# A change to a kernel

A Trainium2 kernel in raw Bass. Each change is traced through the code before it is run; then its result is given, and at the end why.

## The inputs

From the reference program:

~~~python
D_MODEL = 1024
BATCH = 1
SEQ = 1024
DEPTH = 1
N_META = 16
RMS_EPS = 1e-6
MASK_VALUE = -1e30
LB_FLOOR = 1e-30
S5_WIDTH = D_MODEL // 4
S5_GROUP_CH = 16
S5_GROUPS = S5_WIDTH // S5_GROUP_CH
S5_STATE = 64
S5_DT_MIN = 1e-3
S5_DT_MAX = 1e-1
HGRN_WIDTH = D_MODEL // 4
HGRN_HEADS = 4
HGRN_HEAD_DIM = HGRN_WIDTH // HGRN_HEADS
HGRN_CHUNK = 64
ATTN_WIDTH = D_MODEL // 2
ATTN_HEADS = 4
ATTN_V_DIM = ATTN_WIDTH // ATTN_HEADS
ATTN_QK_DIM = ATTN_V_DIM // 2
ATTN_BLOCK = 128
ROPE_THETA = 10000.0
MIX_WIDTH = S5_WIDTH + HGRN_WIDTH + ATTN_WIDTH
IN_SECTION_WIDTHS = (S5_WIDTH, HGRN_WIDTH, HGRN_WIDTH, HGRN_WIDTH, HGRN_WIDTH, ATTN_WIDTH, ATTN_WIDTH, ATTN_WIDTH)
IN_WIDTH = sum(IN_SECTION_WIDTHS)
MOE_GROUPS = 4
MOE_EXPERTS_PER_GROUP = 4
MOE_EXPERTS = MOE_GROUPS * MOE_EXPERTS_PER_GROUP
MOE_TOP_K = 2
MOE_FF = 512
kernel_name = 'hymba_s5_hgrn2_diffattn_hmoe'
~~~

The reference program's inputs, by name, type and shape:

~~~text
x: float32 [1, 1024, 1024]
meta_tokens: float32 [16, 1024]
norm_mix_g: float32 [1, 1024]
w_in: float32 [1, 1024, 2816]
s5_lambda_re: float32 [1, 16, 64]
s5_lambda_im: float32 [1, 16, 64]
s5_log_dt: float32 [1, 16]
s5_b_re: float32 [1, 16, 64, 16]
s5_b_im: float32 [1, 16, 64, 16]
s5_c_re: float32 [1, 16, 16, 64]
s5_c_im: float32 [1, 16, 16, 64]
s5_d: float32 [1, 256]
s5_w_glu: float32 [1, 256, 512]
hgrn_lower_bounds: float32 [1, 256]
hgrn_norm_g: float32 [1, 64]
diff_lambda_q1: float32 [1, 64]
diff_lambda_k1: float32 [1, 64]
diff_lambda_q2: float32 [1, 64]
diff_lambda_k2: float32 [1, 64]
diff_subln_g: float32 [1, 128]
w_out: float32 [1, 1024, 1024]
norm_ffn_g: float32 [1, 1024]
moe_w_group: float32 [1, 1024, 4]
moe_b_group: float32 [1, 4]
moe_w_expert: float32 [1, 1024, 16]
moe_b_expert: float32 [1, 16]
moe_w_gate: float32 [1, 16, 1024, 512]
moe_w_up: float32 [1, 16, 1024, 512]
moe_w_down: float32 [1, 16, 512, 1024]
final_norm_g: float32 [1024]
~~~

## The kernel

This version passes the check below. Parts that the changes do not touch are left out, as marked.

~~~python
from contextlib import ExitStack
import numpy as np
import concourse.bass as bass
from concourse import mybir
F32 = mybir.dt.float32
F32R = mybir.dt.float32r
BF16 = mybir.dt.bfloat16
I32 = mybir.dt.int32
ACT = mybir.ActivationFunctionType
ALU = mybir.AluOpType
AX = mybir.AxisListType
P = 128
D = 1024
KD = D // P
META = 16
X = 1024
L = META + X
NT = X // P
EPS = 1e-6
# ... lines 20 to 28 left out
NG, NPG, NE, FF = 4, 4, 16, 512
SLOTS = X * 2
NB = (SLOTS + NE * (P - 1)) // P
LEAST = SLOTS // P
NB += NB % 2
C_ID, C_MASK, C_TRI, C_ONES, C_HM = 0, 128, 256, 384, 512
# ... lines 35 to 39 left out
P_GMIX, P_S5, P_D, P_LB, P_LAM = 0, 8, 56, 58, 60
# ... lines 41 to 45 left out
RING = 4
# ... lines 47 to 85 left out
def build(nc, a, out):
    ctx = ExitStack()
    with ctx:
        def sem(name):
            return ctx.enter_context(nc.semaphore(name))
        con = ctx.enter_context(nc.sbuf_tensor("con", [P, C_END], F32))
        par = ctx.enter_context(nc.sbuf_tensor("par", [P, P_END], F32))
        sml = ctx.enter_context(nc.sbuf_tensor("sml", [P, 604], F32))
# ... lines 94 to 101 left out
        ps = ctx.enter_context(nc.psum_tensor("ps", [P, 8, 512], F32))
# ... lines 103 to 110 left out
        ident = con[:, C_ID:C_ID + P]
# ... lines 112 to 168 left out
        def pool_project(pool, link):
            for h in range(2 * NS):
                pool_lower(pool, h)
                if h == 4:
                    pool.wait_ge(up_stored, 32)
                    nc.gpsimd.memset(TO, 0.0).then_inc(pool_filled, 1)
                if h == 17:
# ... lines 176 to 178 left out
                    nc.gpsimd.memset(RM[:, META::HC], 0.0).then_inc(pool_filled, 1)
                    nc.gpsimd.memset(QE0, 0.0).then_inc(pool_filled, 1)
        def slot_of(h):
            return 3 if h == 3 else (h - (h > 3)) % 3
        def pool_lower(pool, h):
            i = slot_of(h)
            pool.wait_ge(whi_ready, h + 1)
            nc.gpsimd.tensor_tensor(WLO[i], RAW[i], WHI[i].bitcast(F32), ALU.subtract).then_inc(wlo_ready, 1)
# ... lines 187 to 198 left out
        def sp_project(sp):
            for t in range(9):
# ... lines 201 to 205 left out
                if t == 0:
                    sp.dma_start(GAIN, a["norm_mix_g"].to_broadcast([P, D])).then_inc(params_loaded, 16)
# ... lines 208 to 219 left out
            sp.dma_start(GN, a["hgrn_norm_g"].to_broadcast([P, 64])).then_inc(params_loaded, 16)
# ... lines 221 to 246 left out
        def act_higher(act, h):
            i = slot_of(h)
            act.wait_ge(raw_loaded[i], 16 * sum(slot_of(x) == i for x in range(h + 1)))
            nc.scalar.copy(WHI[i], RAW[i]).then_inc(whi_ready, 1)
# ... lines 251 to 331 left out
        def dve_norm(dve, link, t):
            R = rows(t)
            dve.wait_ge(ssq_ready, t + 1)
            nc.vector.tensor_scalar(VAR[0:R, t:t + 1], SSQ[0:R, t:t + 1], 1.0 / D, EPS, ALU.mult, ALU.add).then_inc(var_ready, 1)
# ... lines 336 to 338 left out
        def dve_lower(dve, t):
            lo, hi = cols(t)
            for j in range(2):
                dve.wait_ge(xhi_ready, 2 * t + j + 1)
                nc.vector.tensor_tensor(XLO[:, 4 * j:4 * j + 4, lo:hi], ps[:, 6 + j, 0:4 * (hi - lo)].rearrange("p (k t) -> p k t", k=4),
                                        XHI[:, 4 * j:4 * j + 4, lo:hi].bitcast(F32), ALU.subtract).then_inc(xlo_ready, 1)
# ... lines 345 to 484 left out
        def take(*shape):
            nonlocal oS
            v = view(oS, *shape)
            oS += int(np.prod(shape))
            return v
# ... lines 490 to 520 left out
        pool_filled, to_loaded, up_stored, us_loaded = sem("pool_filled"), sem("to_loaded"), sem("up_stored"), sem("us_loaded")
# ... lines 522 to 524 left out
        late_loaded = sem("late_loaded")
# ... lines 526 to 536 left out
        def sp_s5_toeplitz(sp):
            sp.wait_ge(pool_filled, 1)
# ... lines 539 to 564 left out
        def act_s5_y(act, b):
# ... lines 566 to 568 left out
            nc.scalar.copy(YO[:, 4 * (b % 2):4 * (b % 2) + 4, :], ps[:, 6 + b % 2, :].rearrange("p (g n) -> p g n", g=4)).then_inc(y_copied, 1)
# ... lines 570 to 639 left out
        def dve_s5_maps(dve, link):
# ... lines 641 to 663 left out
            tt(GB, G3, H3, ALU.subtract).then_inc(g_ready, 1)
# ... lines 665 to 841 left out
        def sp_hgrn(sp):
            sp.dma_start(GS, a["subln_g"].to_broadcast([P, P])).then_inc(gains_loaded, 16)
# ... lines 844 to 852 left out
            sp.dma_start(WGLU, a["w_glu"].rearrange("(k p) n -> p k n", p=P)).then_inc(late_loaded, 16)
# ... lines 854 to 862 left out
        def pool_hgrn(pool, link):
            pool.wait_ge(proj_done, NJ)
            nc.gpsimd.memset(QE1, 0.0).then_inc(pool_filled, 1)
# ... lines 866 to 932 left out
        def act_outputs(act, hp):
            for h in range(2):
                act.wait_ge(o_done, 8 * hp + 7 + h)
                nc.scalar.copy(OH[:, :, P * hp + 64 * h:P * hp + 64 * h + 64], ps[:, 4 + h, :].rearrange("p (t v) -> p t v", t=NT)).then_inc(o_copied, 1)
# ... lines 937 to 942 left out
        def act_turned_outputs(act, hp):
            for h in range(2):
                act.wait_ge(ot_done, 2 * hp + h + 1)
                nc.scalar.copy(mix(2 + hp)[:, 512 * h:512 * h + 512], ps[:, 6 + h, :]).then_inc(hgrn_done, 1)
        def dve_hgrn_bounds(dve, link):
            tt, ts = nc.vector.tensor_tensor, nc.vector.tensor_scalar
            lb = par[:, P_LB:P_LB + 2]
            tt(LBD, lb, lb, ALU.subtract).then_inc(lb_dve, 1)
# ... lines 951 to 957 left out
        def dve_gates(dve, link):
# ... lines 959 to 975 left out
            dve.wait_ge(pool_filled, 2)
# ... lines 977 to 980 left out
        def dve_hgrn_first(dve, link):
# ... lines 982 to 992 left out
            dve.wait_ge(pool_filled, 3)
# ... lines 994 to 998 left out
        def dve_hgrn(dve, link):
            tt, ts, stt = nc.vector.tensor_tensor, nc.vector.tensor_scalar, nc.vector.scalar_tensor_tensor
            dve.wait_ge(proj_done, NJ)
            dve.wait_ge(pool_filled, 4)
# ... lines 1003 to 1048 left out
        def dve_gated_outputs(dve, link, hp):
# ... lines 1050 to 1053 left out
            ts(OMS[hp], OMS[hp], 1.0 / 64, EPS, ALU.mult, ALU.add).then_inc(oms_ready, 1)
# ... lines 1055 to 1069 left out
        def dve_level_step(dve, u, k):
# ... lines 1071 to 1097 left out
            tt(de[:, :, h:], cu[:, :, h:], ref, ALU.subtract).then_inc(d_ready, 1)
# ... lines 1099 to 1156 left out
        def pe_glu(pe, n):
            m, h = (2, 3, 0, 1)[n // 2], n % 2
            if n == 0:
                pe.wait_ge(late_loaded, 16)
# ... lines 1161 to 1170 left out
        def scores(pe, j):
# ... lines 1172 to 1177 left out
            for q_, lv in enumerate(LEVELS):
# ... lines 1179 to 1222 left out
        PR_ = [take(2, L) for _ in range(2)]
        AT = [take(9, P) for _ in range(2)]
        OA = take(2, 512)
        OSQA = take(512)
        assert oS <= oC + 2 * KD * FF
# ... lines 1228 to 1234 stand in the diff
        NMX, SUM, R0, R1, RW = (sml[:, 390 + 4 * i:394 + 4 * i] for i in range(5))
        ASS, HALF, ARS = sml[:, 412:416], sml[:, 416:420], sml[:, 420:424]
        SS2, VA2, SD2, RS2 = (sml[:, 8 * i:8 * i + 8] for i in range(4))
        BR = sml[:, 430:450]
        H1 = view(oV, NT, D)
        xn_d = nc.dram_tensor("xn_d", (X, D), F32, kind="Internal").ap()
        h1_d = nc.dram_tensor("h1_d", (X + P, D), F32, kind="Internal").ap()
        prd_ready, lam_sum, lame_ready, nlam_ready = (
            sem(n) for n in ("prd_ready", "lam_sum", "lame_ready", "nlam_ready"))
        qk_done, max_ready, exp_done, a_ready, ring_ready, ring_free = (
            sem(n) for n in ("qk_done", "max_ready", "exp_done", "a_ready", "ring_ready", "ring_free"))
        asq_ready, ams_ready, oa_ready = sem("asq_ready"), sem("ams_ready"), sem("oa_ready")
        ffn_loaded, xb_loaded = sem("ffn_loaded"), [sem("xb_loaded0"), sem("xb_loaded1")]
        out_done, h1_ready, ss2_ready, va2_ready, sd2_ready, rs2_ready, xn2_ready = (
            sem(n) for n in ("out_done", "h1_ready", "ss2_ready", "va2_ready", "sd2_ready", "rs2_ready", "xn2_ready"))
        xn2_stored, h1_stored = [sem("xn2_stored0"), sem("xn2_stored1")], [sem("h1_stored0"), sem("h1_stored1")]
        NJOB = 4 * NT
        NSTEP = NJOB + 9
        def tile_of(p):
            return NT - 1 - p
        def groups(i):
# ... lines 1256 to 1262 stand in the diff
            ring += [("o", n, None) for n in range(NJOB) if step_of("o", n) == step]
# ... lines 1264 to 1270 stand in the diff
            sp.dma_start(WO, a["w_out"].rearrange("(k p) n -> p k n", p=P)).then_inc(late_loaded, 16)
            sp.wait_ge(s5_done, 4)
            sp.dma_start(GF, a["norm_ffn_g"].to_broadcast([P, D])).then_inc(ffn_loaded, 16)
            sp.dma_start(WRT, a["w_router"].rearrange("(k p) n -> p k n", p=P)).then_inc(ffn_loaded, 16)
            sp.dma_start(BR, a["b_router"].to_broadcast([P, 20])).then_inc(ffn_loaded, 16)
# ... lines 1276 to 1278 left out
            for p in range(NT):
                rows_ = slice(P * tile_of(p), P * tile_of(p) + P)
                if p == NT - 1:
                    sp.wait_ge(ring_free, mix_at[NT - 1])
                    for i, w in enumerate(("w_gate", "w_up")):
                        sp.dma_start(WGU[:, 0:KD, i], a[w][0].rearrange("(k p) n -> p k n", p=P)).then_inc(first_loaded, 16)
                sp.wait_ge(h1_ready, p + 1)
                sp.dma_start(h1_d[rows_, :], H1R[:, p % 2]).then_inc(h1_stored[p % 2], 16)
                sp.wait_ge(xn2_ready, p + 1)
                sp.dma_start(xn_d[rows_, :], XN2[:, p % 2]).then_inc(xn2_stored[p % 2], 16)
                if p + 2 < NT:
                    sp.wait_ge(h1_stored[p % 2], 16 * (p // 2 + 1))
                    sp.wait_ge(ring_free, xt_at[p])
                    sp_residual(sp, p + 2)
        def sp_residual(sp, p):
            sp.dma_start(H1R[:, p % 2], a["x"][P * tile_of(p):P * tile_of(p) + P, :]).then_inc(xb_loaded[p % 2], 16)
        def pool_attention(pool, link):
            link(nc.gpsimd.memset(HALF, -0.5))
# ... lines 1297 to 1303 stand in the diff
                    link(nc.gpsimd.tensor_tensor(ARS, ASS, HALF, ALU.pow))
                    o = OA[:, p % 2].rearrange("p (h v) -> p h v", h=4)
                    link(nc.gpsimd.tensor_tensor(o, o, ARS.unsqueeze(2).to_broadcast([P, 4, P]), ALU.mult))
                    nc.gpsimd.tensor_tensor(o, o, GS8.unsqueeze(1).to_broadcast([P, 4, P]), ALU.mult).then_inc(oa_ready, 1)
                if p >= 1:
                    s = slice(tile_of(p - 1), tile_of(p - 1) + 1)
                    pool.wait_ge(ss2_ready, p)
                    link(nc.gpsimd.tensor_scalar(VA2[:, s], SS2[:, s], 1.0 / D, EPS, ALU.mult, ALU.add))
                    nc.gpsimd.tensor_tensor(RS2[:, s], VA2[:, s], HALF[:, 0:1], ALU.pow).then_inc(rs2_ready, 1)
        def dve_lambda(dve, link):
            dve.wait_ge(lame_ready, 1)
            link(nc.vector.tensor_tensor(NLAM, LAME[:, 1:2], LAME[:, 0:1], ALU.subtract))
# ... lines 1316 to 1342 left out
        def dve_maximum(dve, n, c):
# ... lines 1344 to 1346 left out
            nc.vector.tensor_reduce(NMX[:, 2 * (n % 2) + c:2 * (n % 2) + c + 1], logits(c)[:, KEY0:KEY0 + keys_of(n)], AX.X, ALU.max,
                                    negate=True).then_inc(max_ready, 1)
        def dve_combine(dve, link, j):
# ... lines 1350 to 1353 left out
            if j >= 2:
                dve.wait_ge(ring_free, out_at[j - 2])
# ... lines 1356 to 1359 left out
        def dve_means(dve, link, p):
# ... lines 1361 to 1364 left out
            nc.vector.tensor_scalar(ASS, ASS, 1.0 / P, EPS, ALU.mult, ALU.add).then_inc(ams_ready, 1)
        def dve_residual(dve, p):
            dve.wait_ge(out_done, p + 1)
            dve.wait_ge(xb_loaded[p % 2], 16 * (p // 2 + 1))
# ... lines 1369 to 1372 left out
        def dve_normed(dve, p):
# ... lines 1374 to 1379 left out
            nc.vector.scalar_tensor_tensor(XN2[:, p % 2], H1R[:, p % 2], RS2[:, tile_of(p):tile_of(p) + 1], GF, ALU.mult, ALU.mult).then_inc(xn2_ready, 1)
        def act_attention(act, link):
# ... lines 1382 to 1384 left out
            for n in range(NSTEP):
                if n < NJOB:
                    nk = keys_of(n)
                    while r < len(ring) and ring[r][0] == "t" and step_of(*ring[r][:2]) <= n:
                        act_ring(act, link, r)
                        r += 1
                    for c in range(2):
                        act.wait_ge(max_ready, 2 * n + c + 1)
                        if n >= 2:
                            act.wait_ge(a_ready, n - 1)
                            act.wait_ge(ring_ready, at_ready[n - 2])
# ... lines 1396 to 1401 left out
                while r < len(ring) and step_of(*ring[r][:2]) <= n:
# ... lines 1403 to 1406 left out
            assert r == len(ring)
        def act_square(act, p):
# ... lines 1409 to 1411 left out
            nc.scalar.activation(XN2[:, p % 2], H1R[:, p % 2], ACT.Square,
                                 accum_out=SS2[:, tile_of(p):tile_of(p) + 1]).then_inc(ss2_ready, 1)
        def act_ring(act, link, r):
            kind, n, g = ring[r]
# ... lines 1416 to 1418 left out
            if kind == "t":
                x = [v for v in g if v != "meta"]
                ins = None
                if x:
                    ins = nc.scalar.copy(AT[n % 2][:, x[0]:x[-1] + 1], b[:, 0:P * len(x)].rearrange("p (k q) -> p k q", q=P))
                if "meta" in g:
                    ins = nc.scalar.copy(AT[n % 2][0:META, 8], b[0:META, P * len(x):P * len(x) + P])
                ins.then_inc(ring_free, 1)
            elif kind == "o":
                p, h = n // 4, n % 4
                if h == 0 and p >= 2:
                    act.wait_ge(ring_ready, mix_at[p - 2])
                f(OA[:, p % 2, P * h:P * h + P], b[:, 0:P], ACT.Identity, scale=R1[:, 2 * (n % 2):2 * (n % 2) + 1]).then_inc(ring_free, 1)
                if h == 3:
                    act.wait_ge(ring_free, r + 1)
                    if p:
                        act.wait_ge(ams_ready, p)
                    f(OSQA, OA[:, p % 2], ACT.Square).then_inc(asq_ready, 1)
            elif kind == "m":
                t = tile_of(n)
# ... lines 1439 to 1444 stand in the diff
            for n in range(4, 8):
                pe_glu(pe, n)
            pe.wait_ge(o_copied, 4)
            pe_logits(pe, 0)
# ... lines 1449 to 1455 left out
            for n in range(NSTEP):
                if 0 < n < NJOB:
                    pe_logits(pe, n)
                while r < len(ring) and step_of(*ring[r][:2]) <= n:
# ... lines 1460 to 1481 left out
        def pe_ring(pe, r):
            kind, n, g = ring[r]
            if r >= 2:
                pe.wait_ge(ring_free, r - 1)
            b = slot(r)
            if kind == "t":
                pe.wait_ge(a_ready, n + 1)
                A = PR_[n % 2][:, 0]
                for j, v in enumerate(g):
                    if v == "meta":
                        mm = nc.tensor.transpose(b[0:META, P * j:P * j + P], A[:, 0:META], ident)
                    else:
                        mm = nc.tensor.transpose(b[:, P * j:P * j + P], A[:, META + P * v:META + P * v + P], ident)
            elif kind == "o":
                h = n % 4
                pe.wait_ge(ring_free, at_ready[n])
# ... lines 1498 to 1501 left out
            elif kind == "m":
                pe.wait_ge(oa_ready, n + 1)
                for j, h in enumerate(g):
                    mm = nc.tensor.transpose(b[:, P * j:P * j + P], OA[:, n % 2, P * h:P * h + P], ident)
            elif kind == "x":
# ... lines 1507 to 1517 stand in the diff
            if q == 0:
                pe.wait_ge(late_loaded, 32)
                if p:
                    pe.wait_ge(h1_ready, p)
            if q == 2:
                pe.wait_ge(ring_free, mix_at[p])
            for k in range(4 * late, 4 * late + 4):
                mm = nc.tensor.matmul(ps[:, 2 + 3 * h, :], mix(k)[:, P * t:P * t + P], WO[:, k, 512 * h:512 * h + 512],
                                      start=(k == 0), stop=(k == KD - 1))
# ... lines 1527 to 1529 left out
        LG = take(NT, 20)
        GM, GX, GS_, GP = take(NT), take(NT, 4), take(NT), take(NT)
        OHG, VAL, MX = take(NT, 4), take(NT, 4), take(NT)
        IG, M1, O1, M2, O2, E2 = take(NT, 4), take(NT), take(NT, 4), take(NT), take(NT, 4), take(NT)
        EXO = take(NT, 4, 4)
        OK1, OK2 = take(NT, NE), take(NT, NE)
        RK, CNT, BLK, BASE, BCMP = take(NT, NE), take(NE), take(NE), take(NE), take(NE, 8)
        SLF, BLKF, REM, HOT = take(2, NT), take(2, NT), take(2, NT), take(2 * NT, NB)
        HOTR = take(NT, P).rearrange("p a b -> p (a b)").bitcast(BF16).rearrange("p (n r) -> p n r", r=P)
        HOTB = take(2 * NT, NB).rearrange("p a b -> p (a b)").bitcast(BF16).rearrange("p (n i b) -> p n i b", i=2, b=NB)
        OKB = take(NT, NE // 2).rearrange("p a b -> p (a b)").bitcast(BF16).rearrange("p (t e) -> p t e", t=NT)
        BEFORE, ALL = (take(P // 2).bitcast(BF16) for _ in range(2))
        HOTW = take(2 * NT, 2 * NB).rearrange("p a b -> p (a b)").bitcast(BF16).rearrange("p (n i b) -> p n i b", i=4, b=NB)
        WPART = take(3, NT).rearrange("p a b -> p (a b)").bitcast(BF16).rearrange("p (i n) -> p i n", i=3)
        WREST, IXT, FREE = take(2 * NT), take(NB), take(NB)
        CB, ECMP, EBF, IXF = take(NE), take(NB, NE), take(NB), take(NB)
        NEW, OLD, RUN, PRV, BUF, NHALF, NPR = take(NB), take(NB), take(NB), take(NB), take(NB), take(1), take(1)
        PCMP = take(NB // 2)
        assert oS <= NT * D
# ... lines 1549 to 1563 left out
        def pe_route(pe):
# ... lines 1565 to 1570 left out
            for t in range(NT - 1):
                mm = nc.tensor.matmul(ps[:, 0, NE * (t + 1):P].rearrange("p (t e) -> p t e", e=NE), ALL,
                                      OKB[:, t].unsqueeze(1).to_broadcast([P, NT - 1 - t, NE]), start=False, stop=(t == NT - 2),
# ... lines 1574 to 1586 left out
        def dve_route(dve, link):
# ... lines 1588 to 1601 left out
            dve.wait_ge(ring_free, len(ring))
# ... lines 1603 to 1606 left out
            tt(GX, gl, b4(GM), ALU.subtract).then_inc(rt_gap, 1)
# ... lines 1608 to 1612 left out
            tt(E2, M2, M1, ALU.subtract).then_inc(rt_gap, 1)
# ... lines 1614 to 1642 left out
            for k in range(2):
                tt(HOTR[:, NT * k:NT * k + NT], fl[0][:, NT * k:NT * k + NT].to_broadcast([P, NT, P]),
                   IOTAP.unsqueeze(1).to_broadcast([P, NT, P]), ALU.is_equal).then_inc(slot_hot_ready, 1)
# ... lines 1646 to 1720 left out
        def take_split(n):
            nonlocal oS
            v = split[:, oS - NT * D:oS - NT * D + n]
            oS += n
            return v
        XH, XL = (take_split(2 * D).rearrange("p (b k q) -> p b k q", b=2, k=KD) for _ in range(2))
        HH, HLO = (take_split(FF).rearrange("p (k q) -> p k q", k=FF // P) for _ in range(2))
        WH, WL = ([take_split(D) for _ in range(RING)] for _ in range(2))
        SG, HE = take(FF), take(FF)
        XG = con[:, C_COS:C_COS + 2 * D].rearrange("p (b n) -> p b n", b=2)
        YE = par[:, P_B1:P_END]
        assert oS <= oC
        GFN = view(oC, D)
        NOUT = 3
        OUTB = view(oC + D, NOUT, D)
        OHT = xsplit[:, oC + 6 * D - O_X:oC + 8 * D - O_X].rearrange("p (b t q) -> p b t q", b=2, q=P)
        SQF = view(oC + 8 * D, D)
# ... lines 1738 to 1741 left out
        xgt_ready, xh_ready, xl_ready, sg_ready, he_ready, het_ready, hh_ready, hl_ready, ye_copied = (
            sem(n) for n in ("xgt_ready", "xh_ready", "xl_ready", "sg_ready", "he_ready", "het_ready", "hh_ready",
                             "hl_ready", "ye_copied"))
        wh_ready, wl_dve, wl_pool, chunk_used = sem("wh_ready"), sem("wl_dve"), sem("wl_pool"), sem("chunk_used")
        ix_seen, act_seen = sem("ix_seen"), sem("act_seen")
        ye_stored = sem("ye_stored")
        def chunks(last_block):
            return ([] if last_block else [("gu", k) for k in range(KD)]) + [("down", k) for k in range(FF // P)]
        def raw(kind, k, q):
            if isinstance(q, int):
                return WGU[:, q * KD + k].rearrange("p i n -> p (i n)")
            if kind == "gu":
                return WGU[:, bass.ds(q * KD + k, 1)].rearrange("p a i n -> p (a i n)")
            return WDN[:, bass.ds(q * (FF // P) + k, 1)].rearrange("p a n -> p (a n)")
        def by_dve(c0, place):
            return c0 // RING * (RING - 1) + place // RING * (RING - 1) + place % RING
        USED0 = 5
        def gu_used(b):
            return USED0 + KD if isinstance(b, int) and b == 0 else 12 * b + (USED0 + KD - FF // P)
        def down_used(b, last_block):
            return 12 * b + (USED0 + KD + FF // P + (0 if last_block else KD))
        def counts(b, place):
            if b is None:
                return place, by_dve(0, place), place // RING
            return b * 12 + (KD + place), b * 9 + by_dve(KD, place), b * 3 + (KD // RING + place // RING)
        def blocks(eng, body):
            for par in range(2):
                body(0, par, True, False)
            eng.wait_ge(tables_ready, 1)
            pairs = eng.value_load(npair[0:1, 0:1], min_val=0, max_val=(NB - LEAST) // 2) + LEAST // 2
            with eng.Fori(1, pairs - 1) as j:
                for par in range(2):
                    body(j, par, False, False)
            for par in range(2):
                body(pairs - 1, par, False, True)
            return pairs
        def has(par, last, ahead):
            return not last or par + ahead < 2
        def sp_experts(sp):
            sp.wait_ge(out_done, NT)
            for half in range(2):
                for i, w in enumerate(("w_gate", "w_up")):
                    sp.dma_start(WGU[:, KD + 4 * half:KD + 4 * half + 4, i],
                                 a[w][1, 512 * half:512 * half + 512].rearrange("(k p) n -> p k n", p=P)).then_inc(w_loads[half], 16)
            for i in range(2):
                sp.wait_ge(xn2_stored[i], 16 * NT // 2)
                sp.wait_ge(h1_stored[i], 16 * NT // 2)
            sp.wait_ge(ring_free, xt_at[NT - 1])
            sp.wait_ge(first_loaded, 32)
            sp.dma_start(WDN[:, 0:FF // P], a["w_down"][0].rearrange("(k p) n -> p k n", p=P)).then_inc(first_loaded, 16)
            sp.wait_ge(xg_loaded[0], 16)
            sp.dma_start(WDN[:, FF // P:2 * FF // P], a["w_down"][1].rearrange("(k p) n -> p k n", p=P)).then_inc(wdn_loaded, 16)
            sp.wait_ge(first_loaded, 48)
            sp.wait_ge(tables_ready, 1)
            def body(j, par, first, last):
                b = 2 * j + par
                e, q, new, free, free_second, free_down = (sp.value_load(tab[0:1, bass.ds(b, 1)], min_val=0, max_val=hi)
                                   for tab, hi in ((eblk, NE - 1), (ebuf, 1), (enew, 1), (efree, 12 * NB), (efree2, 12 * NB), (edown, 12 * NB + 12)))
                for half in range(2):
                    sp.wait_ge(w_loads[half], 32 * b + 32)
                    sp.wait_ge(chunk_used, (free, free_second)[half])
                    for i, w in enumerate(("w_gate", "w_up")):
                        sp.dma_start(WGU[:, bass.ds(q * KD + 4 * half, 4), i],
                                     a[w][bass.ds(e, 1), 512 * half:512 * half + 512].rearrange("a (k p) n -> p (a k) n", p=P),
                                     cond=new).then_inc(w_loads[half], 16)
                sp.wait_ge(wdn_loaded, 16 * b + 16)
                sp.wait_ge(chunk_used, free_down)
                sp.dma_start(WDN[:, bass.ds(q * (FF // P), FF // P)], a["w_down"][bass.ds(e, 1)].rearrange("a (k p) n -> p (a k) n", p=P),
                             cond=new).then_inc(wdn_loaded, 16)
            return blocks(sp, body)
        def buffer_of(eng, b):
            return eng.value_load(ebuf[0:1, bass.ds(b, 1)], min_val=0, max_val=1)
        def buffers(eng, b, par, last):
            q = buffer_of(eng, b)
            return q, (buffer_of(eng, b + 1) if has(par, last, 1) else None)
        def pool_experts(pool):
            for t in range(2):
                pool.wait_ge(xn2_stored[t], 16 * NT // 2)
            def gather(b, par):
# ... lines 1821 to 1824 left out
                pool.indirect_dma_start(XG[:, par], None, xn_d, bass.IndirectOffsetOnAxis(ap=ixc[:, par:par + 1], axis=0)).then_inc(xg_loaded[par], 16)
# ... lines 1826 to 1832 left out
            def lower(b, place, kind, k, q):
                pool.wait_ge(wh_ready, counts(b, place)[0] + 1)
                pool.sem_inc(ix_seen, 1)
                nc.gpsimd.tensor_tensor(WL[place % RING], raw(kind, k, q), WH[place % RING].bitcast(F32), ALU.subtract).then_inc(wl_pool, 1)
            lower(None, RING - 1, "gu", RING - 1, 0)
# ... lines 1838 to 1842 left out
            def body(j, par, first, last):
                b = 2 * j + par
                q, q_next = buffers(pool, b, par, last)
                if par and last:
                    columns(b, par, True)
                if has(par, last, 2):
                    pool.wait_ge(xgt_ready, 2 * b + 2)
                    gather(b + 2, par)
                for place, (kind, k) in enumerate(chunks(not has(par, last, 1))):
                    if place % RING == RING - 1:
                        lower(b, place, kind, k, q_next if kind == "gu" else q)
                    if place == RING - 1 and not (par and last):
                        if not first:
                            pool.wait_ge(ye_stored, 16 * b - 16)
                        columns(b, par, False)
                    if place == 2 * RING - 1 and (par or not first):
                        pool.wait_ge(ye_copied, 2 * b)
                        pool.sem_inc(ix_seen, 1)
                        pool.indirect_dma_start(h1_d, bass.IndirectOffsetOnAxis(ap=sixc[:, 1 - par:2 - par], axis=0), YE, None,
                                                compute_op=ALU.add).then_inc(ye_stored, 16)
            return blocks(pool, body)
        def pe_experts(pe):
            def turn_x(j, par):
                pe.wait_ge(xg_loaded[par], 16 * (j + 1))
                for h in range(2):
                    for k in range(4):
                        mm = nc.tensor.transpose(ps[:, 6 + h, P * k:P * k + P], XG[:, par, P * (4 * h + k):P * (4 * h + k) + P], ident)
                    mm.then_inc(xgt_ready, 1)
            def product(b, place, k, n, hi, lo, bank):
                c, dve_parts, pool_parts = counts(b, place)
                first_rows = b is None and k == 0
                passes = ((hi, WH), (lo, WH), (hi, WL))
                if first_rows:
                    passes = ((hi, WH), (hi, WL), (lo, WH))
                pe.wait_ge(wh_ready, c + 1)
                for p_, (x, w) in enumerate(passes):
                    if w is WL:
                        if place % RING == RING - 1:
                            pe.wait_ge(wl_pool, pool_parts + 1)
                        else:
                            pe.wait_ge(wl_dve, dve_parts + 1)
                    elif p_ == 2:
                        pe.wait_ge(xl_ready, 2)
                    for h in range(2):
                        mm = nc.tensor.matmul(ps[:, bank + h, :], x, w[place % RING][:, 512 * h:512 * h + 512],
                                              start=(k == 0 and p_ == 0), stop=(k == n - 1 and p_ == 2))
                mm.then_inc(chunk_used, 1)
            def gate_up(b, par, turn):
# ... lines 1891 to 1893 left out
                else:
                    pe.wait_ge(xl_ready, 2 * b + 2)
                for k in range(KD):
                    product(turn, k, k, KD, XH[:, par, k], XL[:, par, k], 2 * par)
            pe.wait_ge(slots_ready, 1)
            pe.sem_inc(chunk_used, USED0)
            turn_x(0, 0)
# ... lines 1901 to 1913 stand in the diff
                if has(par, last, 2):
                    turn_x(j + 1, par)
                if (par or not first) and not (par and last):
# ... lines 1917 to 1922 stand in the diff
            def higher(b, place, kind, k, q):
                c = counts(b, place)[0]
                if b is not None or place >= RING:
                    act.wait_ge(chunk_used, c + (USED0 - RING + 1))
                    act.sem_inc(act_seen, 1)
                nc.scalar.copy(WH[place % RING], raw(kind, k, q)).then_inc(wh_ready, 1)
            def copy_x(b, par):
                for h in range(2):
                    act.wait_ge(xgt_ready, 2 * b + 1 + h)
                    nc.scalar.copy(XH[:, par, 4 * h:4 * h + 4], ps[:, 6 + h, :].rearrange("p (k q) -> p k q", k=4)).then_inc(xh_ready, 1)
# ... lines 1933 to 1937 left out
            for k in range(RING):
# ... lines 1939 to 1941 left out
            for k in range(RING, KD):
# ... lines 1943 to 1946 left out
            def body(j, par, first, last):
                b = 2 * j + par
                q, q_next = buffers(act, b, par, last)
                for place, (kind, k) in enumerate(chunks(not has(par, last, 1))):
                    if kind == "gu" and k % 4 == 0:
                        act.wait_ge(w_loads[k // 4], 32 * b + 96)
                        act.sem_inc(act_seen, 1)
                    if (kind, k) == ("down", 0):
# ... lines 1955 to 1961 stand in the diff
                    silu(b + 1, 1 - par)
                if has(par, last, 2):
                    copy_x(b + 2, par)
            pairs = blocks(act, body)
            nc.scalar.activation(SD2[:, 0:1], con[:, C_ONES:C_ONES + 1], ACT.Sqrt).then_inc(sd2_ready, 1)
            act.wait_ge(chunk_used, down_used(2 * pairs - 1, True))
            for h in range(2):
                nc.scalar.activation(XH[:, 1, 4 * h:4 * h + 4].rearrange("p k q -> p (k q)"), ps[:, h, :], ACT.Identity,
                                     scale=wcol[:, 1:2]).then_inc(sg_ready, 1)
        def dve_weights_lower(dve, b, place, kind, k, q):
            dve.wait_ge(wh_ready, counts(b, place)[0] + 1)
            nc.vector.tensor_tensor(WL[place % RING], raw(kind, k, q), WH[place % RING].bitcast(F32), ALU.subtract).then_inc(wl_dve, 1)
        def dve_rows_lower(dve, b, par):
            for h in range(2):
                dve.wait_ge(xh_ready, 2 * b + 1 + h)
                x = slice(4 * h, 4 * h + 4)
                nc.vector.tensor_tensor(XL[:, par, x], ps[:, 6 + h, :].rearrange("p (k q) -> p k q", k=4), XH[:, par, x].bitcast(F32),
                                        ALU.subtract).then_inc(xl_ready, 1)
        def dve_experts(dve, link):
            def lower(b, place, kind, k, q):
                dve_weights_lower(dve, b, place, kind, k, q)
            def x_lower(b, par):
                dve_rows_lower(dve, b, par)
# ... lines 1985 to 1990 stand in the diff
                if not b_is_first:
                    dve.wait_ge(ye_stored, 16 * b)
                for h in range(2):
                    nc.vector.tensor_scalar(YE[:, 512 * h:512 * h + 512], ps[:, 4 + h, :], wcol[:, par:par + 1], None, ALU.mult).then_inc(ye_copied, 1)
            def flat(v, par, h):
                return v[:, par, 4 * h:4 * h + 4].rearrange("p k q -> p (k q)")
            def output_lower(par, h):
                nc.vector.scalar_tensor_tensor(flat(XL, par, h), ps[:, h if par else 4 + h, :], wcol[:, par:par + 1], flat(XH, par, h).bitcast(F32),
                                               ALU.mult, ALU.subtract).then_inc(ye_copied, 1)
            def split_outputs_of(b, par):
                dve.wait_ge(chunk_used, down_used(b, False))
                dve.wait_ge(wcol_ready, b + 1)
                for h in range(2):
                    link(nc.vector.tensor_scalar(flat(XH, par, h), ps[:, 4 + h, :], wcol[:, par:par + 1], None, ALU.mult))
                    output_lower(par, h)
            def tokens_of_slots(b):
                dve.wait_ge(wcol_ready, b + 1)
                for k in range(2):
                    link(nc.vector.tensor_scalar(tok8[:, k], con[:, C_128J:C_128J + NT], -1.0, tokc[:, k:k + 1], ALU.mult, ALU.add))
                    nc.vector.tensor_tensor(OHT[:, k], IOTAS.unsqueeze(1).to_broadcast([P, NT, P]), tok8[:, k].unsqueeze(2).to_broadcast([P, NT, P]),
                                            ALU.is_equal).then_inc(slot_rows_ready, 1)
            dve_slot_hot(dve, link)
            for k in range(RING, KD):
                if k % RING < RING - 1:
                    lower(None, k, "gu", k, 0)
            hidden(0, 0)
            x_lower(1, 1)
            dve_slot_tables(dve, link)
            def body(j, par, first, last):
# ... lines 2020 to 2034 stand in the diff
                    x_lower(b + 2, par)
                if par and last:
                    tokens_of_slots(b)
            pairs = blocks(dve, body)
            for h in range(2):
                dve.wait_ge(sg_ready, 2 * pairs + (1 + h))
                output_lower(1, h)
        y_added, ob_ready = sem("y_added"), sem("ob_ready")
        out_stored = [sem(f"out_stored{i}") for i in range(NOUT)]
# ... lines 2044 to 2053 stand in the diff
            for i in range(NOUT):
                sp.wait_ge(out_stored[i], 16 * len(range(i, NT, NOUT)))
        def pe_final(pe, pairs):
            def terms(t, k):
                for h in range(2):
                    for v in (XH, XL):
                        mm = nc.tensor.matmul(ps[:, bank(t) + h, :], OHT[:, k, t], v[:, k, 4 * h:4 * h + 4].rearrange("p k q -> p (k q)"),
                                              start=(k == 0 and v is XH), stop=(k == 1 and v is XL))
                return mm
            pe.wait_ge(slot_rows_ready, 2)
            pe.wait_ge(ye_copied, 4 * pairs - 2)
            for t in range(3):
                terms(t, 0)
            pe.wait_ge(ye_copied, 4 * pairs)
# ... lines 2068 to 2071 left out
                terms(t, 1).then_inc(delta_ready, 1)
        def act_final(act):
            for t in range(NT):
                act.wait_ge(y_added, t + 1)
                nc.scalar.activation(SQF, H1[:, t], ACT.Square, accum_out=SS2[:, t:t + 1]).then_inc(ss2_ready, 1)
# ... lines 2077 to 2091 stand in the diff
                        dve.wait_ge(out_stored[s % NOUT], 16 * (s // NOUT))
                    nc.vector.scalar_tensor_tensor(OUTB[:, s % NOUT], H1[:, s], RS2[:, s:s + 1], GFN, ALU.mult, ALU.mult).then_inc(ob_ready, 1)
        def sp_rest(sp):
            sp_hgrn(sp)
# ... lines 2096 to 2142 left out
def layout(inputs):
    g = {k: np.asarray(v) for k, v in inputs.items()}
    par = np.zeros((P, P_END), np.float32)
    par[:, P_GMIX:P_GMIX + 8] = g["norm_ffn_g"].reshape(8, P).T
    for j, name in enumerate(("s5_lambda_re", "s5_lambda_im")):
        par[:, P_S5 + 16 * j:P_S5 + 16 * j + 16] = np.concatenate([g[name][0].T] * 2)
    par[:, P_S5 + 32:P_S5 + 48] = g["s5_log_dt"][0][None, :]
    par[:, P_D:P_D + 2] = g["s5_d"].reshape(2, P).T
    par[:, P_LB:P_LB + 2] = g["hgrn_lower_bounds"].reshape(2, P).T
    for j, name in enumerate(("diff_lambda_q1", "diff_lambda_k1", "diff_lambda_q2", "diff_lambda_k2")):
        par[0:64, P_LAM + j] = g[name][0]
    b = [g["s5_b_re"][0].transpose(1, 0, 2).reshape(64, 256), g["s5_b_im"][0].transpose(1, 0, 2).reshape(64, 256)]
# ... lines 2155 to 2161 stand in the diff
        "hgrn_norm_g": g["hgrn_norm_g"], "subln_g": g["diff_subln_g"], "norm_ffn_g": g["norm_ffn_g"],
        "final_norm_g": g["final_norm_g"][None], "w_router": router,
        "b_router": np.concatenate([g["moe_b_group"], g["moe_b_expert"]], axis=1),
        "w_gate": g["moe_w_gate"][0], "w_up": g["moe_w_up"][0], "w_down": g["moe_w_down"][0],
    }
def kernel(**inputs):
# ... lines 2168 to 2170 left out
    arrays = {f"in_{k}": np.ascontiguousarray(v) for k, v in layout(inputs).items()}
    a = {k[3:]: nc.dram_tensor(k, v.shape, mybir.dt.from_np(v.dtype), kind="ExternalInput").ap() for k, v in arrays.items()}
    out = nc.dram_tensor("out", (X, D), F32, kind="ExternalOutput").ap()
    build(nc, a, out)
    r = run_bass_kernel_spmd(nc, [arrays], core_ids=[0])
    return np.asarray(r.results[0]["out"]).reshape(1, X, D)
~~~

## The check

Each version is built for the chip and then run in the instruction-level simulator with its race detector on. The run must end, and the outputs must be finite and agree with the reference within bounds. A version can fail by a data race, a semaphore race, a deadlock, NaN or inf, wrong values, a read of memory that it has not written, or a refusal by the build. The simulator fills memory that was never written with NaN and refuses most reads of bytes that still belong to an earlier tile.

## Change 1, to the kernel above

~~~diff
--- before.py
+++ after.py
@@ -1228,7 +1228,8 @@
         oS = oC + 2 * KD * FF
         WO = take(KD, 1024)
         XN2, H1R, XT2 = take(2, D), take(2, D), take(2, KD, P)
-        GF, WRT, LGR = take(D), take(KD, 20), take(NT, 20)
+        GF, WRT, LGR = take(D), take(KD, 32), take(NT, 20)
+        RPART, FOLD = take(P), take(32)
         assert oS <= MEM
         MASKB, IDENTB = (con[:, C_MASK + 64 * i:C_MASK + 64 * i + 64].bitcast(BF16) for i in range(2))
         PRD, LAME, NLAM, GS8 = sml[:, 380:382], sml[:, 382:384], sml[:, 384:385], sml[:, 104:232]
@@ -1256,7 +1257,7 @@
             x = list(range(i + 1)) + ["meta"]
             return [x[b:b + 4] for b in range(0, i + 2, 4)]
         def step_of(kind, n):
-            return n + {"t": 1, "o": 2}[kind] if kind in "to" else 4 * n + {"m": 7, "x": 13 - 2 * (n == NT - 1), "r": 14 - 2 * (n == NT - 1)}[kind]
+            return n + {"t": 1, "o": 2}[kind] if kind in "to" else 4 * n + {"m": 7, "x": 13 - 2 * (n == NT - 1), "r": 14 - 2 * (n == NT - 1), "s": 15 - 3 * (n == NT - 1)}[kind]
         ring = []
         for step in range(NSTEP):
             ring += [("t", n, g) for n in range(NJOB) if step_of("t", n) == step for g in groups(tile_of(n // 4))]
@@ -1264,7 +1265,8 @@
             ring += [("m", p, g) for p in range(NT) if step_of("m", p) == step for g in ((0, 1, 2, 3),)]
             ring += [("x", p, g) for p in range(NT) if step_of("x", p) == step for g in ((0, 1, 2, 3), (4, 5, 6, 7))]
             ring += [("r", p, None) for p in range(NT) if step_of("r", p) == step]
-        at_ready, out_at, mix_at, xt_at = ({n: r + 1 for r, (kind, n, g) in enumerate(ring) if kind == k} for k in "tomx")
+            ring += [("s", p, None) for p in range(NT) if step_of("s", p) == step]
+        at_ready, out_at, mix_at, xt_at, part_at = ({n: r + 1 for r, (kind, n, g) in enumerate(ring) if kind == k} for k in "tomxr")
         def sp_attention(sp):
             sp.wait_ge(o_done, 16)
             sp.wait_ge(glu_done, 8)
@@ -1297,7 +1299,10 @@
             pool.wait_ge(gains_loaded, 32)
             link(nc.gpsimd.tensor_scalar(GS8, GS8, 1.0 - LAM_INIT, None, ALU.mult))
             pool.wait_ge(ffn_loaded, 48)
-            nc.gpsimd.tensor_tensor(WRT, WRT, par[:, P_GMIX:P_GMIX + KD].unsqueeze(2).to_broadcast([P, KD, 20]), ALU.mult).then_inc(pool_filled, 1)
+            nc.gpsimd.tensor_tensor(WRT, WRT, par[:, P_GMIX:P_GMIX + KD].unsqueeze(2).to_broadcast([P, KD, 32]), ALU.mult).then_inc(pool_filled, 1)
+            link(nc.gpsimd.tensor_tensor(FOLD, ident[:, 0:32], ident[:, 32:64], ALU.add))
+            link(nc.gpsimd.tensor_tensor(FOLD, FOLD, ident[:, 64:96], ALU.add))
+            nc.gpsimd.tensor_tensor(FOLD, FOLD, ident[:, 96:128], ALU.add).then_inc(pool_filled, 1)
             for p in range(NT + 1):
                 if p < NT:
                     pool.wait_ge(ams_ready, p + 1)
@@ -1439,6 +1444,8 @@
                 nc.scalar.copy(AQ[:, :, P * t:P * t + P], b.rearrange("p (h q) -> p h q", h=4)).then_inc(ring_free, 1)
             elif kind == "x":
                 nc.scalar.copy(XT2[:, n % 2, g[0]:g[-1] + 1], b[:, 0:P * len(g)].rearrange("p (k q) -> p k q", q=P)).then_inc(ring_free, 1)
+            elif kind == "r":
+                nc.scalar.copy(RPART, b[:, 0:P]).then_inc(ring_free, 1)
             else:
                 nc.scalar.copy(LGR[:, tile_of(n)], b[:, 0:20]).then_inc(ring_free, 1)
         def pe_attention(pe):
@@ -1507,11 +1514,16 @@
                 pe.wait_ge(h1_ready, n + 1)
                 for j, k in enumerate(g):
                     mm = nc.tensor.transpose(b[:, P * j:P * j + P], H1R[:, n % 2, P * k:P * k + P], ident)
-            else:
+            elif kind == "r":
                 pe.wait_ge(ring_free, xt_at[n])
                 pe.wait_ge(pool_filled, 5)
                 for k in range(KD):
-                    mm = nc.tensor.matmul(b[:, 0:20], XT2[:, n % 2, k], WRT[:, k], start=(k == 0), stop=(k == KD - 1))
+                    j = k % 4
+                    mm = nc.tensor.matmul(b[32 * j:32 * j + 32, 0:P], WRT[:, k], XT2[:, n % 2, k], start=(k < 4), stop=(k >= 4))
+            else:
+                pe.wait_ge(ring_free, part_at[n])
+                pe.wait_ge(pool_filled, 6)
+                mm = nc.tensor.matmul(b[:, 0:20], RPART, FOLD[:, 0:20], start=True, stop=True)
             mm.then_inc(ring_ready, 1)
         def pe_out_quarter(pe, p, q):
             t, h, late = tile_of(p), q % 2, q // 2
@@ -1901,13 +1913,16 @@
             gate_up(0, 0, None)
             turn_x(0, 1)
             pe_slot_weights(pe)
-            def body(j, par, first, last):
-                b = 2 * j + par
+            def turn_hidden(b, last_block):
                 pe.wait_ge(he_ready, b + 1)
-                pe.wait_ge(xl_ready, 2 * b + (4 if has(par, last, 1) else 2))
+                pe.wait_ge(xl_ready, 2 * b + (2 if last_block else 4))
                 for k in range(FF // P):
                     mm = nc.tensor.transpose(ps[:, 6, P * k:P * k + P], HE[:, P * k:P * k + P], ident)
                 mm.then_inc(het_ready, 1)
+            def body(j, par, first, last):
+                b = 2 * j + par
+                if not (par and last):
+                    turn_hidden(b, False)
                 if has(par, last, 1):
                     gate_up(b + 1, 1 - par, b)
                 pe.wait_ge(hl_ready, b + 1)
@@ -1917,6 +1932,8 @@
                     pe.wait_ge(ye_copied, 2 * b)
                 for place, (kind, k) in enumerate(chunks(not has(par, last, 1))):
                     if kind == "down":
+                        if last and not par and k == FF // P - 1:
+                            turn_hidden(b + 1, True)
                         product(b, place, k, FF // P, HH[:, k], HLO[:, k], 0 if par and last else 4)
             return blocks(pe, body)
         def act_experts(act):
@@ -1955,7 +1972,7 @@
                         act.wait_ge(wdn_loaded, 16 * b + 32)
                         act.sem_inc(act_seen, 1)
                     higher(b, place, kind, k, q_next if kind == "gu" else q)
-                    if place == RING - 1:
+                    if place == (RING - 2 if par and last else RING - 1):
                         act.wait_ge(het_ready, b + 1)
                         nc.scalar.copy(HH, ps[:, 6, :].rearrange("p (k q) -> p k q", k=4)).then_inc(hh_ready, 1)
                 if has(par, last, 1):
@@ -1985,6 +2002,9 @@
             def hidden(b, par):
                 dve.wait_ge(sg_ready, b + 1)
                 nc.vector.tensor_tensor(HE, SG, ps[:, 2 * par + 1, :], ALU.mult).then_inc(he_ready, 1)
+            def hidden_lower(b):
+                dve.wait_ge(hh_ready, b + 1)
+                nc.vector.tensor_tensor(HLO, ps[:, 6, :].rearrange("p (k q) -> p k q", k=4), HH.bitcast(F32), ALU.subtract).then_inc(hl_ready, 1)
             def outputs_of(b, par, b_is_first):
                 dve.wait_ge(chunk_used, down_used(b, False))
                 dve.wait_ge(wcol_ready, b + 1)
@@ -2020,15 +2040,17 @@
                 b = 2 * j + par
                 q, q_next = buffers(dve, b, par, last)
                 for place, (kind, k) in enumerate(chunks(not has(par, last, 1))):
+                    if place == RING - 2 and par and last:
+                        hidden_lower(b)
                     if place % RING < RING - 1:
                         lower(b, place, kind, k, q_next if kind == "gu" else q)
                     if place == RING - 1:
-                        if (par or not first) and not (par and last):
-                            outputs_of(b - 1, 1 - par, first)
-                        dve.wait_ge(hh_ready, b + 1)
-                        nc.vector.tensor_tensor(HLO, ps[:, 6, :].rearrange("p (k q) -> p k q", k=4), HH.bitcast(F32), ALU.subtract).then_inc(hl_ready, 1)
                         if par and last:
                             split_outputs_of(b - 1, 0)
+                        else:
+                            if par or not first:
+                                outputs_of(b - 1, 1 - par, first)
+                            hidden_lower(b)
                 if has(par, last, 1):
                     hidden(b + 1, 1 - par)
                 if has(par, last, 2):
@@ -2044,10 +2066,11 @@
         def bank(t):
             return (2, 6, 4)[t % 3]
         def sp_final(sp, pairs):
-            sp.wait_ge(ye_stored, 32 * pairs - 32)
-            sp.dma_start(H1, h1_d[0:X].rearrange("(t p) d -> p t d", p=P)).then_inc(late_loaded, 16)
             sp.wait_ge(he_ready, 2 * pairs)
             sp.dma_start(GFN, a["final_norm_g"].to_broadcast([P, D])).then_inc(late_loaded, 16)
+            sp.wait_ge(ye_stored, 32 * pairs - 32)
+            for i in range(2):
+                sp.dma_start(H1[:, 4 * i:4 * i + 4], h1_d[512 * i:512 * i + 512].rearrange("(t p) d -> p t d", p=P)).then_inc(xb_loaded[i], 16)
             for t in range(NT):
                 sp.wait_ge(ob_ready, t + 1)
                 sp.dma_start(out[P * t:P * t + P, :], OUTB[:, t % NOUT]).then_inc(out_stored[t % NOUT], 16)
@@ -2077,15 +2100,19 @@
                 act.wait_ge(va2_ready, t + 1)
                 nc.scalar.activation(SD2[:, t:t + 1], VA2[:, t:t + 1], ACT.Sqrt).then_inc(sd2_ready, 1)
         def dve_final(dve, link):
-            dve.wait_ge(late_loaded, 64)
             for t in range(NT + 1):
+                if t >= 1:
+                    dve.wait_ge(ss2_ready, NT + t)
+                    nc.vector.tensor_scalar(VA2[:, t - 1:t], SS2[:, t - 1:t], 1.0 / D, EPS, ALU.mult, ALU.add).then_inc(va2_ready, 1)
                 if t < NT:
+                    if t % 4 == 0:
+                        dve.wait_ge(xb_loaded[t // 4], 16 * (NT // 2 + 1))
                     dve.wait_ge(delta_ready, t + 1)
                     nc.vector.tensor_tensor(H1[:, t], ps[:, bank(t):bank(t) + 2, :].rearrange("p b n -> p (b n)"), H1[:, t], ALU.add).then_inc(y_added, 1)
                 if t >= 1:
                     s = t - 1
-                    dve.wait_ge(ss2_ready, NT + s + 1)
-                    nc.vector.tensor_scalar(VA2[:, s:s + 1], SS2[:, s:s + 1], 1.0 / D, EPS, ALU.mult, ALU.add).then_inc(va2_ready, 1)
+                    if s == 0:
+                        dve.wait_ge(late_loaded, 48)
                     dve.wait_ge(sd2_ready, s + 2)
                     link(nc.vector.reciprocal(RS2[:, s:s + 1], SD2[:, s:s + 1]))
                     if s >= NOUT:
@@ -2155,7 +2182,7 @@
     c = [g["s5_c_re"][0].transpose(2, 0, 1).reshape(64, 256), g["s5_c_im"][0].transpose(2, 0, 1).reshape(64, 256)]
     par[:, P_B1:P_B1 + 256], par[:, P_B2:P_B2 + 256] = np.concatenate(b), np.concatenate(b[::-1])
     par[:, P_C1:P_C1 + 256], par[:, P_C2:P_C2 + 256] = np.concatenate(c), np.concatenate(c[::-1])
-    router = np.concatenate([g["moe_w_group"][0], g["moe_w_expert"][0]], axis=1)
+    router = np.concatenate([g["moe_w_group"][0], g["moe_w_expert"][0], np.zeros((D, 12), np.float32)], axis=1)
     return {
         "consts": constants(), "params": par, "norm_mix_g": g["norm_mix_g"].reshape(1, D), "x": g["x"][0], "meta_tokens": g["meta_tokens"],
         "w_in": g["w_in"][0], "w_glu": g["s5_w_glu"][0], "w_out": g["w_out"][0],
~~~

### Trace

1. Inventory.
 - WRT grows from [8,20] to [8,32]; LGR shifts; RPART (128) and FOLD (32) are new.
 - Ring kind "s" is added, with `part_at` for "r".
 - Pool scales 32 columns and builds FOLD, raising `pool_filled` to 6.
 - ACT copies the "r" bank to RPART and the "s" bank to LGR.
 - PE "r" writes four 32-partition strips; "s" multiplies RPART by FOLD.
 - PE experts: `turn_hidden` (HE to bank 6); the last block's turn moves into the previous body, before down chunk 3.
 - ACT copies HH at place 2 in the last block.
 - DVE `hidden_lower` (HLO) runs before place 2 in the last block; `split_outputs_of` stays at place 3.
 - Final: H1 loads in halves on `xb_loaded`; GFN on `late_loaded`; VA2 moves earlier.
 - Router gains 12 zero columns.

2. Space. Growth is 96+128+32 = 256 words, 1 KiB per partition. MEM is left out, so no total can be formed. The previous tenants of FOLD's bytes are left out too; Pool writes it after `ffn_loaded` 48, which SP issues after `o_done` 16, `glu_done` 8 and `s5_done` 4.

3. Router strips. For k=0..3, `start=(k < 4)` opens strips 0, 32, 64, 96; k=4..7 add to the same strips. Does one start clear another's bits? The Trainium skill's PSUM page says that a first matmul clears the bank only on the quadrants written, so four strips stay independent. Different column tiles may share a bank. RPART[32j+c, q] is strip j's partial logit. FOLD[p,c] sums four identity slices, so it is 1 where p%32 = c. The "s" product gives all eight terms for token q. All 128 partitions of the bank are written before ACT reads them, and the padding weights are zeros that really were loaded.

4. Ring timing. Tile 0: x 13, r 14, s 15. Tile 3: 25, 26, 27. Tile 6: 37, 38, 39. Tile 7: x 39, r 40, s 40, with NSTEP 41. At step 40 "r" is listed before "s", and "s" waits `ring_free` for `part_at[7]`, which ACT raises on handling "r". RPART has one buffer: "r" of tile n comes at 4n+14, "s" of tile n-1 at 4n+11, and tile 7's at 40 against 39. ACT's ring wait is in left-out lines; its copies follow ring order. FOLD: `pool.wait_ge`-style links separate the three adds, and PE waits for 6: memsets up to 4 (DVE waits for that value), WRT 5, FOLD 6.

5. Hidden turn, possible cycle. Let B be the last block. In body B-1 PE reaches `if last and not par and k == FF // P - 1:` and waits `he_ready` B+1. Does that need down chunk 3 to finish? ACT handles places 0..11, then `silu(b + 1, 1 - par)`. Its place 11 waits for the chunk four earlier, gate/up 7, which is done. DVE lowers places 8, 9, 10, then `hidden(b + 1, 1 - par)`. Neither needs down 3. `xl_ready` 2B+2 covers blocks 0..B. No cycle. Bank 6 is free, because PE already passed `pe.wait_ge(hl_ready, b + 1)` for B-1, and HLO is the last reader of that bank.

6. Hidden turn, the buffers. PE now runs down 2 of B-1, four transposes of block B with `mm.then_inc(het_ready, 1)`, and then down 3 of B-1, which reads `HH[:, k], HLO[:, k]` with k=3. HH and HLO are single: `HH, HLO = (take_split(FF)...`. What keeps ACT's copy for block B off HH until down 3 ends? `het_ready` B+1 no longer does, since it comes before down 3.

7. The remaining guard is `act.wait_ge(chunk_used, c + (USED0 - RING + 1))`, that is c+2. `counts(B, place)` gives c = 12B+8+place. `chunk_used` starts at 5, block 0's gate/up adds 8, and each body before the last adds 12. After bodies 0..B-2 it is 12B+1; eight gate/up and three down products of body B-1 bring it to 12B+12; down 3 brings it to 12B+13.
 - Middle body b, copy at place 3: the wait is 12b+8+3+2 = 12b+13, so all four down products of b-1 are finished.
 - Last block, copy at place 2: the wait is 12B+8+2+2 = 12B+12, so only down 2 is finished.
 With B=31, for instance, the wait is 384 and the needed value is 385.

8. Does another ACT wait cover this? Places 0 and 1 wait for 12B+10 and 12B+11. `wdn_loaded` concerns weights. `higher` precedes the copy in the loop, but place 3's wait of 12B+13 now comes after it. So `nc.scalar.copy(HH, ps[:, 6, :]...)` can start once the transposes finish, while PE's down 3 is starting its six matmuls. It writes all four slices, HH[:, 3] among them, and nothing orders that write after the reads.

9. DVE has the same opening. At place 2 `hidden_lower(b)` runs before `lower`. Places 0 and 1 wait only on `wh_ready`, whose ACT writers waited for at most 12B+11; `hh_ready` B+1 carries ACT's 12B+12. HLO is overwritten with down 3's second pass, `lo` = HLO[:, 3], still not ordered before it. `split_outputs_of` waits `down_used(B-1)` = 12(B-1)+5+8+4+8 = 12B+13, but only later.

10. Final stage. `xb_loaded[i]` gets four residual loads, 64, then the H1 half, 80 = 16*(4+1). `late_loaded` is WGLU 16, WO 32, GFN 48, matching the wait. VA2 for t-1 precedes the H1 add of t, and ACT needs only that. No count breaks.

11. Weighing. Router folding and the final loads hold on the printed lines. The early turn of the last block leaves ACT's HH write and DVE's HLO write unordered with PE's down 3 reads of block B-1. The missing edge exists on every run, and the two sides become ready together. The forecast is a data race in SBUF on HH, with HLO next; wrong values would only be its consequence.

Verdict before the run: it fails with a data race (chance of passing: 4 in 100).

### Result

The version failed with a data race.

~~~text
RaceCondition: Single-core race (core 0)
WRITE(split) without proper synchronization with prior op READ(split) which is PE instruction #5564, but this WRITE is only synchronized with PE instructions through #5558.
Prior Instruction I-11499 :  PE Matmult out=[dt.float32@ps_set+2560:[[4096, 128], [1, 512]]] in=[dt.float32r@split_set+12800:[[13312, 128], [1, 512]], dt.float32r@split_set+4480:[[13312, 128], [1, 128]]] start_tensor_calc=False stop_tensor_calc=True tile_size=(128, 128) tile_position=(0, 0)  update:S[chunk_used]++1
Current Instruction I-3549 : ACT TensorCopy wait:S[het_ready]>=R[Activation_tmp_3546] out=[dt.float32r@split_set+4096:[[13312, 128], [1, 512]]] in=[dt.float32@ps_set+3072:[[4096, 128], [1, 512]]]  update:S[hh_ready]++1
~~~

## Trying a fix

Steps 7 and 8 found this: ACT I-3549 writes HH (split_set+4096) after het_ready; PE #5564 reads HH[:, 3] (+4480) in down 3. Copying HH after place 3's `higher` supplies the missing chunk_used wait, and hh_ready then covers step 9's HLO.

~~~diff
--- before.py
+++ after.py
@@ -1973,5 +1973,5 @@
                         act.sem_inc(act_seen, 1)
                     higher(b, place, kind, k, q_next if kind == "gu" else q)
-                    if place == (RING - 2 if par and last else RING - 1):
+                    if place == RING - 1:
                         act.wait_ge(het_ready, b + 1)
                         nc.scalar.copy(HH, ps[:, 6, :].rearrange("p (k q) -> p k q", k=4)).then_inc(hh_ready, 1)
~~~

Place 3 waits for 12B+13, which includes down 3 of block B-1, so both HH and HLO writes follow its reads. PE still turns early. DVE may wait for `hh_ready` before lowering place 2, but ACT's place 3 needs no part of block B from DVE, so no cycle appears. No count or space changes. The remaining risk is a fault in the final loads or another buffer that the first race hid. Chance of passing: 86 in 100.

The patched version passed the check.

The pass confirms that the simulator finds no race once the HH copy follows place 3's `higher`; the patched version was not run on a chip. The patch cures the fault, and HLO needs no patch of its own, since `hidden_lower` waits for `hh_ready`. It gives up the change's earlier HH copy, which now also follows the place 3 weight copy, and so DVE's place 2 lowering follows it too. The try's reason for the absence of a cycle needs a correction: ACT's place 3 does need block B's results from DVE, since down 3 of B-1 stands behind `turn_hidden`, which waits for `he_ready` B+1 and `xl_ready` 2B+2. DVE raises both before its body of block B begins, so there is still no cycle. `turn_hidden` stays early.

## Why change 1 failed

The rule comes from the message and the Trainium skill's overview: engines run independently, and unsynchronised access to the same memory is a real hazard. Before the change PE issued block B's transposes after all of B-1's down products, and the HH copy followed place 3's `higher`. Either `het_ready` B+1 or that `chunk_used` wait for 12B+13 was enough to keep both overwrites behind the reads, and the change took both guards away. A chip would be exposed to wrong hidden values (block B's in place of B-1's) in down 3, though no chip run shows it.

The trace in hindsight. The forecast was right. Steps 6 and 7 decided it, and both hold. The second overwrite, HLO in step 9, follows from the code but is not named by the message. Step 2's space total and step 4's ring wait on ACT rested on left-out lines; the patched version's pass settles both for the build and the simulator only.

To carry over. When a step whose signal releases the overwrite of a single buffer is moved ahead of that buffer's last read, look for another wait, direct or through another engine, that keeps each overwrite behind the read. Where that wait is for a count, recompute it at its new place and compare it with the count that the last read brings about.
